# A change to a kernel

A Trainium2 kernel in Tile for eight cores. Each change is traced through the code before it is run; then its result is given, and at the end why.

## The inputs

From the reference program:

~~~python
D_MODEL = 1024
BATCH = 1
SEQ = 1024
DEPTH = 1
GRID_W = 64
CTX_LEN = 256
NA_HEADS = 8
NA_DH = 64
NA_W = NA_HEADS * NA_DH
NA_KH = 8
NA_KW = 16
GDN_HEADS = 4
GDN_DK = 128
GDN_DV = 128
GDN_W = GDN_HEADS * GDN_DV
GDN_QKV_W = 2 * GDN_HEADS * GDN_DK + GDN_W
GDN_CHUNK = 64
CONV_K = 5
ROPE_AXIS_DIM = GDN_DK // 2
ROPE_BASE = 10000.0
EPS = 1e-6
MIX_W = NA_W + GDN_W
IN_WIDTHS = (NA_W, NA_W, NA_W, NA_W, GDN_QKV_W, GDN_W, 2 * GDN_HEADS, 2 * GDN_HEADS)
IN_DIM = sum(IN_WIDTHS)
IN_SPLITS = tuple(int(s) for s in np.cumsum(IN_WIDTHS)[:-1])
kernel_name = 'hybrid_natten_gdn_diffusion_block'
_drawn_inputs = setup_float32
def setup_float32(seed: int = 0) -> dict:
    key = jax.random.key(0)
    ks = jax.random.split(key, 16)
    f32 = jnp.float32
    nrm = lambda kk, shape, s: jax.random.normal(kk, shape, f32) * s
    x = nrm(ks[0], (BATCH, SEQ, D_MODEL), 1.0)
    c = nrm(ks[1], (BATCH, D_MODEL), 1.0)
    ctx = nrm(ks[2], (BATCH, CTX_LEN, D_MODEL), 1.0)
    c_ctx = nrm(ks[3], (D_MODEL,), 1.0)
    w_ada = nrm(ks[4], (DEPTH, D_MODEL, 3 * D_MODEL), 0.5 * D_MODEL ** -0.5)
    b_ada = nrm(ks[5], (DEPTH, 3 * D_MODEL), 0.01)
    g_pre = 1.0 + nrm(ks[6], (DEPTH, D_MODEL), 0.02)
    g_post = 1.0 + nrm(ks[7], (DEPTH, D_MODEL), 0.02)
    w_in = nrm(ks[8], (DEPTH, D_MODEL, IN_DIM), D_MODEL ** -0.5)
    conv_w = nrm(ks[9], (DEPTH, CONV_K, GDN_QKV_W), CONV_K ** -0.5)
    rpb = nrm(ks[10], (DEPTH, NA_HEADS, 2 * NA_KH - 1, 2 * NA_KW - 1), 0.1)
    A_log = jnp.log(jax.random.uniform(ks[11], (DEPTH, 2, GDN_HEADS), f32, 1.0, 16.0))
    dt = jnp.exp(jax.random.uniform(ks[12], (DEPTH, 2, GDN_HEADS), f32,
                                    math.log(1e-3), math.log(1e-1)))
    dt_bias = dt + jnp.log(-jnp.expm1(-dt))
    gdn_norm_w = 1.0 + nrm(ks[13], (DEPTH, GDN_DV), 0.02)
    w_out = nrm(ks[14], (DEPTH, MIX_W, D_MODEL), MIX_W ** -0.5)
    return {'x': x, 'c': c, 'ctx': ctx, 'c_ctx': c_ctx, 'w_ada': w_ada, 'b_ada': b_ada,
            'g_pre': g_pre, 'g_post': g_post, 'w_in': w_in, 'conv_w': conv_w, 'rpb': rpb,
            'A_log': A_log, 'dt_bias': dt_bias, 'gdn_norm_w': gdn_norm_w, 'w_out': w_out}
def setup_float32(seed=0):
    import zlib
    import numpy as np
    out = dict(_drawn_inputs(seed))
    spreads = {}
    factors = {'b_ada': 4.821, 'g_pre': 6.551, 'g_post': 8.0, 'rpb': 8.0, 'gdn_norm_w': 8.0}
    for name, (base, spread) in spreads.items():
        noise = np.random.default_rng([zlib.crc32(name.encode()), seed]).standard_normal(out[name].shape)
        drawn = base * np.exp(spread * noise) if base else spread * noise
        out[name] = jnp.asarray(drawn.astype(out[name].dtype))
    for name, factor in factors.items():
        out[name] = (out[name] * factor).astype(out[name].dtype)
    return out
def setup_inputs():
    return {k: jnp.asarray(v).astype(jnp.bfloat16) for k, v in setup_float32(0).items()}
~~~

## The kernel

This version passes the check below. Parts that the changes do not touch are left out, as marked.

~~~python
import numpy as np
import ml_dtypes
from concourse import mybir
import concourse.bass as bass
from concourse.libnrt import get_dma_mask_from_physical, logical_to_physical_core_id
from concourse.kernels.custom_comms.mesh import (
    tile_mesh_allgather_device,
    tile_mesh_alltoall_device,
)
AF = mybir.ActivationFunctionType
ALU = mybir.AluOpType
AX = mybir.AxisListType
BF = mybir.dt.bfloat16
HF = mybir.dt.float16
F32 = mybir.dt.float32
NEG = -1.0e30
G8 = [list(range(8))]
# ... lines 18 to 24 stand in the diff
    return np.ascontiguousarray(np.asarray(a, np.float32).astype(np.float16))
def _mkap(ap, dims):
    from concourse.ap import AP
    return AP(tensor=ap.tensor, offset=ap.offset, ap=dims)
def _peers(arm):
    base = arm.logical - arm.logical % 8
    def to(r):
        ph = logical_to_physical_core_id(base + r, arm.node_id_4)
        return ph % 8, get_dma_mask_from_physical(int(arm) % 128, ph)
    return arm.logical % 8, to
def _tables():
# ... lines 36 to 42 stand in the diff
            f15[0, s * 5 + k, s * 5 + k] = 1
            f15[1, s * 5 + k, s * 5 + 4 - k] = 1
    t["f15"] = _bf(f15)
    r15 = np.zeros((2, 15, 15), np.float32)
    r15[0] = np.eye(15)
    r15[1] = np.eye(15)[::-1]
    t["r15"] = _bf(r15)
    r31 = np.zeros((2, 31, 31), np.float32)
    r31[0] = np.eye(31)
    r31[1] = np.eye(31)[::-1]
    t["r31"] = _bf(r31)
    tok = np.arange(1024)
    inv = 10000.0 ** (-np.arange(0, 64, 2, dtype=np.float64) / 64)
    ar = (tok // 64)[:, None] * inv[None, :]
# ... lines 57 to 68 stand in the diff
    t["cb"] = _bf(np.concatenate([eye, rev, np.where(j[None, :] >= j[:, None], 0.0, NEG)], 1))
    lm = np.zeros((128, 7, 64), np.float32)
    for l, b in enumerate(LEVELS):
        nb = np.arange(64) // b
        lm[:, l, :] = -1.0 * ((j[:, None] // b) == (2 * nb[None, :] + 1))
    t["ch"] = _hf(np.concatenate([eye, rev, lm.reshape(128, 448)], 1))
    deltas = [(-3, 0), (-2, 0), (-1, 0), (0, 0), (1, 0), (2, 0), (3, 0),
              (-2, 1), (-1, 1), (0, 1), (1, 1), (2, 1)]
    nm = np.zeros((2, 128, 12, 128), np.float32)
    for d in range(2):
        for bi, (dl, mk) in enumerate(deltas):
# ... lines 80 to 83 left out
            cs = np.clip(qc - 8, 0, 48)
            ok = (kc[None, :] >= cs[:, None]) & (kc[None, :] < cs[:, None] + 16)
            if mk:
                dr = 2 * dn + kb[None, :] - qa[:, None]
                ok &= (dr >= -4) & (dr <= 3)
            nm[d, :, bi, :] = np.where(ok, 0.0, NEG)
    t["nmask"] = _bf(nm)
    return t
def kernel(tc, ins, outs):
    nc = tc.nc
    out = outs[0]
    T = _tables()
    D = {k: nc.inline_tensor(v, name="tb_" + k) for k, v in T.items()}
    sy = nc.sync
    pid = sy.partition_id()
    dr = sy.snap(pid % 2)
    hd = sy.snap(pid // 2)
# ... lines 101 to 106 left out
    with ExitStack() as es:
        sb = es.enter_context(tc.sbuf_pool(name="sb", bufs=1))
        ps = es.enter_context(tc.psum_pool(name="ps", bufs=4))
        ps2 = es.enter_context(tc.psum_pool(name="ps2", bufs=2))
        dp = es.enter_context(tc.tile_pool(name="dp", bufs=1, space=bass.MemoryType.DRAM))
        tmp = es.enter_context(tc.sbuf_pool(name="tmp", bufs=1))
        def bank(dt=F32, name="b"):
            return ps.tile([128, 512 if dt == F32 else 1024], dt, name=name, tag="b")
        def t_(shape, dt=HF, name=None, tag=None):
            return sb.tile(shape, dt, name=name, tag=tag or name)
        aq = nc.scalar
# ... lines 118 to 142 stand in the diff
        cwr = t_([15, 128], BF, name="cwr")
        f15 = t_([15, 15], BF, name="f15")
# ... lines 145 to 204 stand in the diff
            nc.gpsimd.tensor_copy(out=Dm[g][:], in_=ident.unsqueeze(1).to_broadcast([128, 5, 128]))
            nc.gpsimd.tensor_copy(out=DT[g][:], in_=ident.unsqueeze(1).to_broadcast([128, 5, 128]))
# ... lines 207 to 309 stand in the diff
        tm = [qn, kn, tv]
        sx = t_([128, 3, 4, 128], name="sx")
        rx = t_([128, 3, 4, 128], name="rx")
        def KN(n):
# ... lines 314 to 319 left out
        def evac(out, in_):
            if ec[0] % 2 == 0:
                nc.scalar.copy(out=out, in_=in_)
# ... lines 323 to 333 stand in the diff
                raw, off = (rawc, n * 128) if n < 2 else (rawx, (n - 2) * 128)
                for tap in range(5):
                    nc.tensor.matmul(pc[:, a * 128:(a + 1) * 128], raw[:, s, off + tap:off + tap + 128], wd[:, s * 5 + tap, :], start=tap == 0, stop=tap == 4)
            ln = len(grp)
            nc.scalar.activation(out=tm[s][:, grp[0]:grp[0] + ln, :], in_=pc[:, 0:ln * 128].rearrange("p (a b) -> p a b", b=128), func=AF.Silu)
        zs = t_([128, 8, 128], name="zs")
        ba = t_([128, 10, 16], F32, name="ba")
        def tokproj(n):
# ... lines 342 to 350 stand in the diff
            nc.vector.tensor_copy(out=Vaug[:, n:n + 2, :], in_=pzv[:, :, 0:64])
        sk = t_([128, 6], F32, name="sk")
        sq = t_([128, 6], F32, name="sq")
        def sumsq(src, dst, lo, hi, mul):
            for n in range(lo, hi):
                jk = tmp.tile([128, 128], HF, name="jk", tag="jk", bufs=2)
                nc.scalar.activation(out=jk[:], in_=src[:, n, :], func=AF.Square, accum_out=dst[:, n:n + 1])
            nc.gpsimd.tensor_scalar(out=dst[:, lo:hi], in0=dst[:, lo:hi], scalar1=mul, scalar2=mul * 1e-6, op0=ALU.mult, op1=ALU.add)
            nc.gpsimd.tensor_tensor(out=dst[:, lo:hi], in0=dst[:, lo:hi], in1=nhalf[:, 0:hi - lo], op=ALU.pow)
        def l2n(src, dst, lo, hi):
            for n in range(lo, hi):
                nc.vector.tensor_scalar(out=src[:, n, :], in0=src[:, n, :], scalar1=dst[:, n:n + 1], scalar2=None, op0=ALU.mult)
        def do_rope(src):
            xv = src[:, 2:6, :]
            r1_ = tmp.tile([128, 4, 128], HF, name="r1_", tag="r1_", bufs=2)
            r2_ = tmp.tile([128, 4, 128], HF, name="r2_", tag="r2_", bufs=2)
            nc.vector.tensor_tensor(out=r1_[:], in0=xv, in1=rope[:, 0, 0:4, :], op=ALU.mult)
            xw = xv.rearrange("p a (x h d) -> p (a x) h d", x=2, h=2)
            sw = rope[:, 1, 0:4, :].rearrange("p a (x h d) -> p (a x) h d", x=2, h=2)
            rw = r2_[:].rearrange("p a (x h d) -> p (a x) h d", x=2, h=2)
            for h in range(2):
                nc.vector.tensor_tensor(out=rw[:, :, h, :], in0=xw[:, :, 1 - h, :], in1=sw[:, :, h, :], op=ALU.mult)
            nc.vector.tensor_tensor(out=xv, in0=r1_[:], in1=r2_[:], op=ALU.add)
        def rev_send(t, src):
            pr = bank(F32, "pr")
            for j in range(4):
                nc.tensor.matmul(pr[:, j * 128:(j + 1) * 128], rev, src[:, 5 - j, :], start=True, stop=True)
            evac(sx[:, t], pr[:].rearrange("p (a b) -> p a b", b=128))
        qa = t_([64, 1024], name="qa")
        ka = t_([64, 1280], name="ka")
# ... lines 381 to 403 stand in the diff
        sumsq(qn, sq, 2, 6, 128.0)
        do_rope(kn)
        do_rope(qn)
# ... lines 407 to 414 left out
        with tc.collective(replica_groups=G8, sems=1, stream="pair", shared_outs=[rx[:]]) as cc:
            for arm in tc.SwitchCoreId([mybir.EngineType.Pool], n=512):
                r, to = _peers(arm)
                pp, mm = to(r ^ 1)
                cc.remote_dma(rx[:], sx[:], remote_sem=cc.sems[0], pid=pp, routing_id=arm.pa.rid, dma_engine_mask=mm)
                cc.wait_inc(cc.sems[0], bin(mm).count("1"), acquire=[rx[:]])
        tokproj(6)
        tokproj(8)
        sumsq(kn, sk, 0, 2, 1.0)
        l2n(kn, sk, 0, 2)
        braw = pt_([128, 10], "braw")
# ... lines 426 to 454 stand in the diff
        nc.tensor.matmul(gp[:, 0:10], tri[:], gg[:], start=True, stop=True)
        nc.tensor.matmul(gp[:, 16:26], ones_f[:], gg[:], start=True, stop=True)
        ngc = pt_([128, 10], "ngc")
        nc.vector.tensor_scalar(out=ngc[:], in0=gp[:, 0:10], scalar1=-1.0, scalar2=None, op0=ALU.mult)
        eg = pt_([128, 10], "eg")
        nc.scalar.activation(out=eg[:], in_=gp[:, 0:10], func=AF.Exp)
        gl = pt_([128, 10], "gl")
        nc.scalar.activation(out=gl[:], in_=gp[:, 16:26], func=AF.Exp)
        ek = pt_([128, 10], "ek")
        nc.vector.tensor_tensor(out=ek[:], in0=gp[:, 16:26], in1=ngc[:], op=ALU.add)
        nc.scalar.activation(out=ek[:], in_=ek[:], func=AF.Exp)
        dec = t_([128, 10, 128], name="dec", tag="xx0")
        for lo, hi in ((0, 4), (4, 8), (8, 10)):
            pd = bank(F32, "pd")
            for n in range(lo, hi):
                o = pd[:, (n - lo) * 128:(n - lo + 1) * 128]
                nc.tensor.matmul(o, gg[:, n:n + 1].to_broadcast([128, 128]), tri[:], start=True, stop=False)
                nc.tensor.matmul(o, identb[:], negm[:], start=False, stop=True)
            for n in range(lo, hi):
                nc.scalar.activation(out=dec[:, n, :], in_=pd[:, (n - lo) * 128:(n - lo + 1) * 128], func=AF.Exp, bias=ngc[:, n:n + 1])
        Bq = t_([128, 12, 128], BF, name="Bq")
        Brv = Brev[:].rearrange("p (d b) c -> p d (b c)", b=2)
        for (lo, hi, src0) in ((0, 4, 0), (4, 7, 4), (7, 11, 1), (11, 12, 5)):
# ... lines 478 to 541 left out
        def na_T(i):
            j0, nk, b0, W = na_geo(i)
            pT = bank(HF, "pTt")
            for a in range(nk + 2):
                nc.tensor.transpose(pT[:, a * 128:(a + 1) * 128], Ps[i][:, a * 128:(a + 1) * 128], ident)
            PT = tmp.tile([128, 896], HF, name="PT", tag="PT", bufs=2)
# ... lines 548 to 552 left out
        def na_O(i):
            j0, nk, b0, W = na_geo(i)
            PT = PTs[i]
            pO = bank(F32, "pO")
            vch = [j0 + a + 2 for a in range(nk)] + [0, 1]
            for a, vc in enumerate(vch):
                nc.tensor.matmul(pO[:, 0:64], PT[:, a * 128:(a + 1) * 128], Vaug[:, vc, :], start=a == 0, stop=a == nk + 1)
            nc.vector.reciprocal(out=rcp[:, i:i + 1], in_=sums[:, i:i + 1])
            nc.vector.scalar_tensor_tensor(out=a2i[:, slot(i), 0:64], in0=pO[:, 0:64].unsqueeze(1), scalar=rcp[:, i:i + 1], in1=zs[:, i:i + 1, 0:64], op0=ALU.mult, op1=ALU.mult)
        def half(ap, b, par):
            return ap.rearrange("p (n t b) -> p t n b", t=2, b=b)[:, par]
        def halves(ap, b, par):
            return ap.rearrange("p a (n t b) -> p t (a n) b", t=2, b=b)[:, par]
        def inv_X(l, b, g):
# ... lines 567 to 587 stand in the diff
        Mt = t_([128, 10, 128], name="Mt")
        QT = t_([128, 10, 128], name="QT")
        def v5(p, lo, hi):
            return p[:, lo * 128:hi * 128].rearrange("p (a b) -> p a b", b=128)
        def yz1(g):
            lo, hi = g * 5, g * 5 + 5
            p1 = ps2.tile([128, 1024], F32, name="p1", tag="na")
            for n in range(lo, hi):
                nc.tensor.matmul(p1[:, (n - lo) * 128:(n - lo + 1) * 128], Dm[g][:, n - lo, :], bkd[:, n, :], start=True, stop=True)
            nc.scalar.copy(out=Yt[:, lo:hi, :], in_=v5(p1, 0, 5))
            lx = max(lo, 2)
            p3 = ps2.tile([128, 1024], F32, name="p3", tag="na")
            for n in range(lx, hi):
                nc.tensor.matmul(p3[:, (n - lo) * 128:(n - lo + 1) * 128], Dm[g][:, n - lo, :], qkT[:, n, :], start=True, stop=True)
            nc.vector.tensor_copy(out=ZT[:, lx:hi, :], in_=v5(p3, lx - lo, 5))
        def yz2(g):
            lo, hi = g * 5, g * 5 + 5
            lx = max(lo, 2)
            p2 = ps2.tile([128, 1024], F32, name="p2", tag="na")
            for n in range(lo, hi):
                nc.tensor.matmul(p2[:, (n - lo) * 128:(n - lo + 1) * 128], nkg[:, n, :], Yt[:, n, :], start=True, stop=True)
            nc.scalar.copy(out=Mt[:, lo:hi, :], in_=v5(p2, 0, 5))
            p4 = ps2.tile([128, 1024], F32, name="p4", tag="na")
            for n in range(lx, hi):
                o = p4[:, (n - lo) * 128:(n - lo + 1) * 128]
                nc.tensor.matmul(o, nkg[:, n, :], ZT[:, n, :], start=True, stop=False)
                nc.tensor.matmul(o, qd[:, n, :], ident, start=False, stop=True)
            nc.vector.tensor_copy(out=QT[:, lx:hi, :], in_=v5(p4, lx - lo, 5))
        St = [t_([128, 128], name=f"St{n}") for n in range(10)]
        def scan(n):
            if n < 9:
                pS = bank(F32, "pS")
                nc.tensor.matmul(pS[:, 0:128], Yt[:, n, :], TV(n), start=True, stop=n == 0)
                if n:
                    nc.tensor.matmul(pS[:, 0:128], Mt[:, n, :], St[n][:], start=False, stop=True)
                    nc.vector.scalar_tensor_tensor(out=St[n + 1][:], in0=St[n][:], scalar=gl[:, n:n + 1], in1=pS[:, 0:128], op0=ALU.mult, op1=ALU.add)
                else:
                    nc.vector.tensor_copy(out=St[n + 1][:], in_=pS[:, 0:128])
            if n >= 2:
                po = bank(F32, "po")
# ... lines 628 to 645 stand in the diff
            mk_AQ(n)
        na_S(1)
        na_T(0)
        fill = []
        for i in range(2, 8):
            fill.append([lambda i=i: na_S(i), lambda i=i: (na_T(i - 1), na_O(i - 2))])
        fill.append([lambda: na_T(7), lambda: (na_O(6), na_O(7))])
        for l, b in enumerate(LEVELS):
# ... lines 654 to 663 left out
        for l, b in enumerate(LEVELS):
# ... lines 665 to 677 left out
        pz = bank(F32, "pgz")
# ... lines 679 to 686 left out
        for h in range(4):
            junk = tmp.tile([128, 1024], BF, name="junk2", tag="junk", bufs=2)
# ... lines 689 to 695 left out
        for m in range(4):
            nc.tensor.transpose(pmx[0:64, m * 128:(m + 1) * 128], a2o[:, 2 * m, 0:64], ident[:])
            nc.tensor.transpose(pmx[64:128, m * 128:(m + 1) * 128], a2o[:, 2 * m + 1, 0:64], rev[:])
        for h in range(4):
            nc.tensor.transpose(pmx[:, (4 + h) * 128:(5 + h) * 128], mg[:, h, :], ident[:])
# ... lines 701 to 703 left out
        py = []
        ssy = pt_([128, 2], "ssy")
        for h in range(2):
            p = bank(F32, "py")
            for m in range(8):
                nc.tensor.matmul(p[:, :], mixT[:, m, :], wout[:, m, h * 512:(h + 1) * 512], start=m == 0, stop=m == 7)
            junk = tmp.tile([128, 1024], BF, name="junk3", tag="junk", bufs=2)
            nc.scalar.activation(out=junk[:, 0:512], in_=p[:, :], func=AF.Square, accum_out=ssy[:, h:h + 1])
            py.append(p)
        rsy = pt_([128, 1], "rsy")
        nc.gpsimd.tensor_tensor(out=rsy[:], in0=ssy[:, 0:1], in1=ssy[:, 1:2], op=ALU.add)
        nc.gpsimd.tensor_scalar(out=rsy[:], in0=rsy[:], scalar1=1.0 / 1024, scalar2=1e-6, op0=ALU.mult, op1=ALU.add)
        nc.gpsimd.tensor_tensor(out=rsy[:], in0=rsy[:], in1=nhalf[:, 0:1], op=ALU.pow)
        res = t_([128, 1024], F32, name="res", tag="wada")
        resb = t_([128, 1024], BF, name="resb")
# ... lines 719 to 725 stand in the diff
~~~

## The check

Each version is built for the chip and then run in the instruction-level simulator with its race detector on. The run must end, and the outputs must be finite and agree with the reference within bounds. A version can fail by a data race, a semaphore race, a deadlock, NaN or inf, wrong values, a read of memory that it has not written, or a refusal by the build. The simulator fills memory that was never written with NaN and refuses most reads of bytes that still belong to an earlier tile. Tile gives a tile its slot at its first write; tiles of one tag take their slots in the order in which the code first writes them, while other ready work may be reordered; a deadlock over slots is found when the kernel is built.

## Change 1, to the kernel above

~~~diff
--- before.py
+++ after.py
@@ -18,7 +18,8 @@
 KSET = [(0, 4), (0, 4), (0, 5), (1, 6), (2, 7), (3, 8), (4, 8), (4, 8)]
 LEVELS = [1, 2, 4, 8, 16, 32, 64]
 def input_shard_spec():
-    return {"w_ada": (None, None, ("core_a", "core_b", "hbm"))}
+    a8 = ("core_a", "core_b", "hbm")
+    return {"w_ada": (None, None, a8), "x": (None, a8, None), "ctx": (None, a8, None)}
 def _bf(a):
     return np.ascontiguousarray(np.asarray(a, np.float32).astype(ml_dtypes.bfloat16))
 def _hf(a):
@@ -36,7 +37,6 @@
     t = {}
     eye = np.eye(128, dtype=np.float32)
     rev = eye[::-1].copy()
-    permt = np.stack([eye, rev])
     f15 = np.zeros((2, 15, 15), np.float32)
     for s in range(3):
         for k in range(5):
@@ -57,12 +57,12 @@
     ac = (tok % 64)[:, None] * inv[None, :]
     C = np.concatenate([np.cos(ar), np.cos(ar), np.cos(ac), np.cos(ac)], 1)
     S = np.concatenate([-np.sin(ar), np.sin(ar), -np.sin(ac), np.sin(ac)], 1)
-    rope = np.zeros((2, 128, 2, 8, 128), np.float32)
+    rope = np.zeros((2, 128, 2, 4, 128), np.float32)
     for d in range(2):
         for n, T in enumerate((C, S)):
             TT = T if d == 0 else T[::-1]
-            rope[d, :, n] = TT.reshape(8, 128, 128).transpose(1, 0, 2)
-    t["dirh"] = _hf(np.concatenate([permt, rope.reshape(2, 128, 2048)], 2))
+            rope[d, :, n] = TT[0:512].reshape(4, 128, 128).transpose(1, 0, 2)
+    t["rope"] = _hf(rope.reshape(2, 128, 1024))
     j = np.arange(128)
     tri = (j[:, None] <= j[None, :]).astype(np.float32)
     t["tri"] = tri
@@ -118,25 +118,20 @@
         pv = t_([48, 128], BF, name="pv")
         aq.dma_start(out=pv[0:8, :], in_=ins["c"][0].rearrange("(k p) -> k p", p=128))
         aq.dma_start(out=pv[8:16, :], in_=ins["c_ctx"].rearrange("(k p) -> k p", p=128))
+        wada = t_([128, 8, 384], BF, name="wada")
+        sy.dma_start(out=wada[:], in_=ins["w_ada"][0].rearrange("(k p) n -> p k n", p=128))
         cb = t_([128, 384], BF, name="cb")
-        sy.dma_start(out=cb[:], in_=D["cb"][:, :])
+        aq.dma_start(out=cb[:], in_=D["cb"][:, :])
         identb, revb, negm = cb[:, 0:128], cb[:, 128:256], cb[:, 256:384]
         aq.dma_start(out=pv[16:40, :], in_=ins["b_ada"][0].rearrange("(k p) -> k p", p=128))
         aq.dma_start(out=pv[40:48, :], in_=ins["g_pre"][0].rearrange("(k p) -> k p", p=128))
-        wada = t_([128, 8, 384], BF, name="wada")
-        sy.dma_start(out=wada[:], in_=ins["w_ada"][0].rearrange("(k p) n -> p k n", p=128))
+        xt = t_([128, 1024], BF, name="xt")
+        sy.dma_start(out=xt[:], in_=ins["x"][0])
+        ct = t_([32, 1024], BF, name="ct")
+        sy.dma_start(out=ct[:], in_=ins["ctx"][0])
         ch = t_([128, 704], name="ch")
         ident, rev = ch[:, 0:128], ch[:, 128:256]
         lmask = ch[:, 256:704].rearrange("p (l c) -> p l c", l=7)
-        dirh = t_([128, 2176], name="dirh")
-        perm = dirh[:, 0:128]
-        rope = dirh[:, 128:2176].rearrange("p (t a c) -> p t a c", t=2, a=8)
-        sy.dma_start(out=dirh[:, 0:128], in_=D["dirh"][bass.ds(dr, 1), :, 0:128].rearrange("o p n -> (o p) n"))
-        xt = []
-        for i in range(2):
-            xi = t_([128, 1024], BF, name=f"xc{i}")
-            sy.dma_start(out=xi[:], in_=ins["ctx"][0, bass.ds(dr * (128 - 256 * i) + 128 * i, 128), :])
-            xt.append(xi)
         sy.dma_start(out=ch[:], in_=D["ch"][:, :])
         wv = ins["w_in"][0].rearrange("(k p) n -> p k n", p=128)
         wg = t_([128, 8, 3, 128], BF, name="wg")
@@ -145,60 +140,177 @@
         r15 = t_([15, 15], BF, name="r15")
         r31 = t_([31, 31], BF, name="r31")
         rpb = t_([15, 31], BF, name="rpb")
+        gpr = t_([8, 128], BF, name="gpr")
         alog = t_([128, 2], BF, name="alog")
-        small = [
-            lambda: [sy.dma_start(out=cwr[s * 5:(s + 1) * 5, :], in_=ins["conv_w"][0, :, bass.ds(hd * 128 + 512 * s, 128)]) for s in range(3)],
-            lambda: sy.dma_start(out=f15[:], in_=D["f15"][bass.ds(dr, 1)].rearrange("o p n -> (o p) n")),
-            lambda: sy.dma_start(out=rpb[:], in_=ins["rpb"][0, bass.ds(pid, 1)].rearrange("o p n -> (o p) n")),
-            lambda: sy.dma_start(out=r15[:], in_=D["r15"][bass.ds(dr, 1)].rearrange("o p n -> (o p) n")),
-            lambda: sy.dma_start(out=r31[:], in_=D["r31"][bass.ds(dr, 1)].rearrange("o p n -> (o p) n")),
-        ]
-        def ldx(i):
-            xi = t_([128, 1024], BF, name=f"xx{i}", tag=f"xx{i}")
-            sy.dma_start(out=xi[:], in_=ins["x"][0, bass.ds(dr * (896 - 256 * i) + 128 * i, 128), :])
-            xt.append(xi)
         def ldg(s):
             sy.dma_start(out=wg[:, :, s, :], in_=wv[:, :, bass.ds(hd * 128 + (2048 + 512 * s), 128)])
-        gpr = t_([8, 128], BF, name="gpr")
-        small.append(lambda: sy.dma_start(out=gpr[:], in_=ins["g_post"][0].rearrange("(k p) -> k p", p=128)))
-        for i in range(8):
-            ldx(i)
-            if i < 6:
-                small[i]()
-        for s in (1, 2, 0):
-            ldg(s)
+        sy.dma_start(out=alog[:, 0:1], in_=ins["A_log"][0].rearrange("d h -> (d h)")[bass.ds(dr * 4 + hd, 1)].partition_broadcast(128))
+        sy.dma_start(out=alog[:, 1:2], in_=ins["dt_bias"][0].rearrange("d h -> (d h)")[bass.ds(dr * 4 + hd, 1)].partition_broadcast(128))
+        ldg(1)
+        for s in range(3):
+            sy.dma_start(out=cwr[s * 5:(s + 1) * 5, :], in_=ins["conv_w"][0, :, bass.ds(hd * 128 + 512 * s, 128)])
+        sy.dma_start(out=f15[:], in_=D["f15"][bass.ds(dr, 1)].rearrange("o p n -> (o p) n"))
+        sy.dma_start(out=gpr[:], in_=ins["g_post"][0].rearrange("(k p) -> k p", p=128))
+        ldg(0)
+        sy.dma_start(out=rpb[:], in_=ins["rpb"][0, bass.ds(pid, 1)].rearrange("o p n -> (o p) n"))
+        sy.dma_start(out=r15[:], in_=D["r15"][bass.ds(dr, 1)].rearrange("o p n -> (o p) n"))
+        sy.dma_start(out=r31[:], in_=D["r31"][bass.ds(dr, 1)].rearrange("o p n -> (o p) n"))
+        ldg(2)
         wqk = t_([128, 8, 128], BF, name="wqk")
         wtm = t_([128, 8, 208], BF, name="wtm")
         sy.dma_start(out=wtm[:, :, 0:64], in_=wv[:, :, bass.ds(pid * 64 + 1024, 64)])
         sy.dma_start(out=wtm[:, :, 64:128], in_=wv[:, :, bass.ds(pid * 64 + 1536, 64)])
         sy.dma_start(out=wtm[:, :, 128:192], in_=wv[:, :, bass.ds(pid * 64 + 3584, 64)])
         sy.dma_start(out=wtm[:, :, 192:208], in_=wv[:, :, 4096:4112])
-        sy.dma_start(out=alog[:, 0:1], in_=ins["A_log"][0].rearrange("d h -> (d h)")[bass.ds(dr * 4 + hd, 1)].partition_broadcast(128))
-        sy.dma_start(out=alog[:, 1:2], in_=ins["dt_bias"][0].rearrange("d h -> (d h)")[bass.ds(dr * 4 + hd, 1)].partition_broadcast(128))
+        ropet = t_([128, 1024], name="ropet")
+        rope = ropet[:].rearrange("p (t a c) -> p t a c", t=2, a=4)
+        sy.dma_start(out=ropet[:], in_=D["rope"][bass.ds(dr, 1)].rearrange("o p n -> (o p) n"))
+        sy.dma_start(out=wqk[:, :, 0:64], in_=wv[:, :, bass.ds(pid * 64, 64)])
+        sy.dma_start(out=wqk[:, :, 64:128], in_=wv[:, :, bass.ds(pid * 64 + 512, 64)])
         tri = t_([128, 128], F32, name="tri")
         sy.dma_start(out=tri[:], in_=D["tri"][:, :])
-        sy.dma_start(out=dirh[:, 128:2176], in_=D["dirh"][bass.ds(dr, 1), :, 128:2176].rearrange("o p n -> (o p) n"))
         nmask = t_([128, 12, 128], BF, name="nmask")
         sy.dma_start(out=nmask[:], in_=D["nmask"][bass.ds(dr, 1)].rearrange("o p a b -> (o p) a b"))
-        sy.dma_start(out=wqk[:, :, 0:64], in_=wv[:, :, bass.ds(pid * 64, 64)])
-        sy.dma_start(out=wqk[:, :, 64:128], in_=wv[:, :, bass.ds(pid * 64 + 512, 64)])
         gnw = t_([128, 128], BF, name="gnw")
         sy.dma_start(out=gnw[:], in_=ins["gdn_norm_w"][0].partition_broadcast(128))
-        xown = t_([128, 1024], BF, name="xown")
-        sy.dma_start(out=xown[:], in_=ins["x"][0, bass.ds(pid * 128, 128), :])
         wout = t_([128, 8, 1024], BF, name="wout")
         sy.dma_start(out=wout[:], in_=ins["w_out"][0].rearrange("(k p) n -> p k n", p=128))
+        ss = t_([128, 4], F32, name="ss")
+        nc.vector.memset(ss[:], 1.0)
         nhalf = t_([128, 16], F32, name="nhalf")
         nc.vector.memset(nhalf[:], -0.5)
+        zpad = t_([1, 640], BF, name="zpad")
+        nc.vector.memset(zpad[:], 0.0)
         ones_b = t_([128, 128], name="ones_b")
         nc.vector.memset(ones_b[:], 1.0)
         ones_f = t_([128, 128], F32, name="ones_f")
         nc.vector.memset(ones_f[:], 1.0)
         Vaug = t_([128, 10, 64], name="Vaug")
         scr = dp.tile([1, 640], BF, name="scr")
-        zpad = t_([1, 640], BF, name="zpad")
-        nc.vector.memset(zpad[:], 0.0)
         nc.gpsimd.dma_start(out=scr[:, :], in_=zpad[:])
+        rawx = t_([128, 3, 516], name="rawx")
+        rawc = t_([128, 3, 260], name="rawc")
+        nc.gpsimd.memset(rawx[:, :, 0:2], 0.0)
+        nc.gpsimd.memset(rawc[:, :, 0:2], 0.0)
+        nc.gpsimd.memset(rawc[:, :, 258:260], 0.0)
+        def pt_(shape, name, dt=F32):
+            return sb.tile(shape, dt, name=name)
+        pvT = bank(BF, "pvT")
+        nc.tensor.transpose(pvT[:, 0:48], pv[:, :], identb[0:48, 0:48])
+        pvs = t_([128, 48], F32, name="pvs")
+        nc.vector.tensor_copy(out=pvs[:], in_=pvT[:, 0:48])
+        th = t_([128, 16], F32, name="th")
+        nc.scalar.activation(out=th[:], in_=pvT[:, 0:16], func=AF.Tanh, scale=0.5)
+        sc = t_([128, 16], name="sc")
+        nc.vector.scalar_tensor_tensor(out=sc[:], in0=th[:], scalar=1.0, in1=pvs[:, 0:16], op0=ALU.add, op1=ALU.mult)
+        mp = bank(F32, "mp")
+        for jb in range(3):
+            for k in range(8):
+                nc.tensor.matmul(mp[:, 2 * jb:2 * jb + 2], wada[:, k, jb * 128:(jb + 1) * 128],
+                                 sc[:].rearrange("p (v k) -> p k v", v=2)[:, k, :], start=k == 0, stop=k == 7)
+        mods = t_([128, 6], F32, name="mods")
+        nc.vector.tensor_scalar(out=mods[:], in0=mp[:, 0:6], scalar1=0.5, scalar2=None, op0=ALU.mult)
+        mall = t_([128, 8, 6], F32, name="mall")
+        tile_mesh_allgather_device(tc, mall[:], mods[:], "R p f -> S p R f", replica_groups=G8)
+        junk = tmp.tile([128, 1024], BF, name="junk", tag="junk")
+        junk2 = tmp.tile([128, 1024], BF, name="junkb", tag="junkb")
+        nc.scalar.activation(out=junk[:, 0:512], in_=xt[:, 0:512], func=AF.Square, accum_out=ss[:, 0:1])
+        nc.vector.scalar_tensor_tensor(out=junk2[:, 0:512], in0=xt[:, 512:1024], scalar=1.0, in1=xt[:, 512:1024],
+                                       op0=ALU.mult, op1=ALU.mult, accum_out=ss[:, 1:2])
+        nc.scalar.activation(out=junk[0:32, 512:1024], in_=ct[:, 0:512], func=AF.Square, accum_out=ss[0:32, 2:3])
+        nc.vector.scalar_tensor_tensor(out=junk2[0:32, 512:1024], in0=ct[:, 512:1024], scalar=1.0, in1=ct[:, 512:1024],
+                                       op0=ALU.mult, op1=ALU.mult, accum_out=ss[0:32, 3:4])
+        rst = t_([128, 2], F32, name="rst")
+        ssv = ss[:].rearrange("p (v h) -> p h v", h=2)
+        nc.vector.tensor_tensor(out=rst[:], in0=ssv[:, 0, :], in1=ssv[:, 1, :], op=ALU.add)
+        nc.vector.tensor_scalar(out=rst[:], in0=rst[:], scalar1=1.0 / 1024, scalar2=1e-6, op0=ALU.mult, op1=ALU.add)
+        nc.gpsimd.tensor_tensor(out=rst[:], in0=rst[:], in1=nhalf[:, 0:2], op=ALU.pow)
+        PdX = t_([128, 256], name="PdX")
+        PdC = t_([32, 64], name="PdC")
+        nc.vector.tensor_scalar(out=PdX[:], in0=ch[:, 0:256], scalar1=rst[:, 0:1], scalar2=None, op0=ALU.mult)
+        nc.vector.tensor_scalar(out=PdC[:, 0:32], in0=ident[0:32, 0:32], scalar1=rst[0:32, 1:2], scalar2=None, op0=ALU.mult)
+        nc.vector.tensor_scalar(out=PdC[:, 32:64], in0=rev[0:32, 96:128], scalar1=rst[0:32, 1:2], scalar2=None, op0=ALU.mult)
+        pX = [ps2.tile([128, 1024], F32, name=f"pX{h}", tag="na") for h in range(2)]
+        pC = bank(F32, "pC")
+        for k in range(8):
+            nc.tensor.matmul(pX[k // 4][:, (k % 4) * 256:(k % 4 + 1) * 256], xt[:, k * 128:(k + 1) * 128], PdX[:], start=True, stop=True)
+        for k in range(8):
+            nc.tensor.matmul(pC[:, k * 64:(k + 1) * 64], ct[:, k * 128:(k + 1) * 128], PdC[:], start=True, stop=True)
+        cwp = bank(F32, "cwp")
+        nc.tensor.matmul(cwp[:, 0:15], cwr[:], f15[:], start=True, stop=True)
+        cw = t_([128, 15], F32, name="cw")
+        r1p = bank(F32, "r1p")
+        nc.tensor.matmul(r1p[0:31, 0:15], rpb[:], r15[:], start=True, stop=True)
+        r1 = t_([31, 15], BF, name="r1")
+        madd = t_([128, 24, 2], F32, name="madd")
+        nc.vector.tensor_tensor(out=madd[:], in0=mall[:].rearrange("p r (j v) -> p (r j) v", v=2),
+                                in1=pvs[:, 16:40].unsqueeze(2).to_broadcast([128, 24, 2]), op=ALU.add)
+        Gm = t_([128, 8, 2], F32, name="Gm")
+        nc.vector.scalar_tensor_tensor(out=Gm[:], in0=madd[:, 8:16, :], scalar=1.0, in1=pvs[:, 40:48].unsqueeze(2).to_broadcast([128, 8, 2]),
+                                       op0=ALU.add, op1=ALU.mult)
+        hs = t_([128, 2, 8, 160], name="hs")
+        for k in range(8):
+            px_ = pX[k // 4][:, (k % 4) * 256:(k % 4 + 1) * 256].rearrange("p (d c) -> p d c", d=2)
+            pc_ = pC[:, k * 64:(k + 1) * 64].rearrange("p (d c) -> p d c", d=2)
+            for v, (src_, lo, hi) in enumerate(((px_, 0, 128), (pc_, 128, 160))):
+                if (k + v) % 2 == 0:
+                    nc.scalar.activation(out=hs[:, :, k, lo:hi], in_=src_, func=AF.Identity,
+                                         scale=Gm[:, k, v:v + 1], bias=madd[:, k, v:v + 1])
+                else:
+                    nc.vector.tensor_scalar(out=hs[:, :, k, lo:hi], in0=src_, scalar1=Gm[:, k, v:v + 1],
+                                            scalar2=madd[:, k, v:v + 1], op0=ALU.mult, op1=ALU.add)
+        hA = t_([128, 4, 8, 160], name="hA")
+        hB = t_([128, 4, 8, 160], name="hB")
+        hAB = (hA, hB)
+        with tc.collective(replica_groups=G8, sems=2, stream="hT", shared_outs=[hA[:], hB[:]]) as cc:
+            for arm in tc.SwitchCoreId([mybir.EngineType.Pool], n=512):
+                r, to = _peers(arm)
+                first = 1 if r >= 4 else 0
+                mask = None
+                for d in (first, 1 - first):
+                    slot_ = r if d == 0 else 7 - r
+                    dst = hAB[slot_ // 4][:, slot_ % 4]
+                    mm = 0xffff
+                    for q in range(d, 8, 2):
+                        mm &= to(q)[1]
+                    mask = mm
+                    cc.remote_dma_fused([bass.RemoteDMATransfer(
+                        dma_engine_mask=mm, src=hs[:, d],
+                        dsts=[bass.Dst(dst, rid=arm.pa.rid, pnc=to(q)[0], write_sem=cc.sems[slot_ // 4].sem) for q in range(d, 8, 2)])])
+                n_ = 4 * bin(mask).count("1")
+                cc.wait_inc(cc.sems[0], n_, acquire=[hA[:]])
+                cc.wait_inc(cc.sems[1], n_, acquire=[hB[:]])
+        nc.vector.tensor_copy(out=cw[:], in_=cwp[:, 0:15])
+        nc.vector.tensor_copy(out=r1[:], in_=r1p[0:31, 0:15])
+        r2p = bank(F32, "r2p")
+        nc.tensor.matmul(r2p[0:15, 0:31], r1[:], r31[:], start=True, stop=True)
+        r2 = t_([15, 31], BF, name="r2")
+        nc.vector.tensor_copy(out=r2[:], in_=r2p[0:15, 0:31])
+        wd = t_([128, 15, 128], name="wd")
+        for a in (5, 6, 7, 8, 9, 0, 1, 2, 3, 4, 10, 11, 12, 13, 14):
+            nc.vector.tensor_scalar(out=wd[:, a, :], in0=ident, scalar1=cw[:, a:a + 1], scalar2=None, op0=ALU.mult)
+        al = pt_([128, 2], "al")
+        nc.vector.tensor_copy(out=al[:], in_=alog[:])
+        eA = pt_([128, 1], "eA")
+        nc.scalar.activation(out=eA[:], in_=al[:, 0:1], func=AF.Exp)
+        gpp = bank(BF, "gpp")
+        nc.tensor.transpose(gpp[:, 0:8], gpr[:], identb[0:8, 0:8])
+        ggc = pt_([128, 8], "ggc")
+        nc.vector.tensor_tensor(out=ggc[:], in0=gpp[:, 0:8], in1=madd[:, 16:24, 0], op=ALU.mult)
+        gdg = t_([128, 8, 128], name="gdg")
+        for k in range(8):
+            nc.vector.tensor_scalar(out=gdg[:, k, :], in0=ident[:], scalar1=ggc[:, k:k + 1], scalar2=None, op0=ALU.mult)
+        grow = t_([128, 1024], F32, name="grow")
+        for h in range(2):
+            pg = bank(F32, "pg")
+            nc.tensor.matmul(pg[:, :], ones_b[:], gdg[:, 4 * h:4 * h + 4, :].rearrange("p a b -> p (a b)"), start=True, stop=True)
+            nc.vector.tensor_copy(out=grow[:, h * 512:(h + 1) * 512], in_=pg[:, :])
+        nc.gpsimd.dma_start(out=scr[0, 48:48 + 465].rearrange("(a b) -> a b", a=15), in_=r2[:])
+        Brev = t_([128, 14, 64], BF, name="Brev")
+        for a2 in range(2):
+            off = 48 + (-6 - (1 - a2) + 7) * 31 + (0 - 63 + 15)
+            src = _mkap(scr[0, off:off + 1], [[1, 64], [31, 14], [1, 64]])
+            nc.gpsimd.dma_start(out=Brev[a2 * 64:(a2 + 1) * 64, :, :], in_=src)
         Dm = [t_([128, 5, 128], name=f"Dm{g}") for g in range(2)]
         DT = [t_([128, 5, 128], name=f"DT{g}") for g in range(2)]
         for g in range(2):
@@ -207,103 +319,6 @@
         lm5 = t_([128, 7, 5, 64], name="lm5")
         for l in range(7):
             nc.gpsimd.tensor_copy(out=lm5[:, l], in_=lmask[:, l:l + 1, :].to_broadcast([128, 5, 64]))
-        pvT = bank(BF, "pvT")
-        nc.tensor.transpose(pvT[:, 0:48], pv[:, :], identb[0:48, 0:48])
-        pvs = t_([128, 48], F32, name="pvs")
-        nc.vector.tensor_copy(out=pvs[:], in_=pvT[:, 0:48])
-        sc = t_([128, 16], name="sc")
-        nc.scalar.activation(out=sc[:], in_=pvT[:, 0:16], func=AF.Silu)
-        mp = bank(F32, "mp")
-        for jb in range(3):
-            for k in range(8):
-                nc.tensor.matmul(mp[:, 2 * jb:2 * jb + 2], wada[:, k, jb * 128:(jb + 1) * 128],
-                                 sc[:].rearrange("p (v k) -> p k v", v=2)[:, k, :], start=k == 0, stop=k == 7)
-        mods = t_([128, 6], F32, name="mods")
-        nc.vector.tensor_copy(out=mods[:], in_=mp[:, 0:6])
-        mall = t_([128, 8, 6], F32, name="mall")
-        tile_mesh_allgather_device(tc, mall[:], mods[:], "R p f -> S p R f", replica_groups=G8)
-        madd = t_([128, 24, 2], F32, name="madd")
-        nc.vector.tensor_tensor(out=madd[:], in0=mall[:].rearrange("p r (j v) -> p (r j) v", v=2),
-                                in1=pvs[:, 16:40].unsqueeze(2).to_broadcast([128, 24, 2]), op=ALU.add)
-        Gm = t_([128, 8, 2], F32, name="Gm")
-        nc.vector.tensor_scalar(out=Gm[:], in0=madd[:, 8:16, :], scalar1=1.0, scalar2=None, op0=ALU.add)
-        nc.vector.tensor_tensor(out=Gm[:], in0=Gm[:], in1=pvs[:, 40:48].unsqueeze(2).to_broadcast([128, 8, 2]), op=ALU.mult)
-        def pt_(shape, name, dt=F32):
-            return sb.tile(shape, dt, name=name)
-        cwp = bank(F32, "cwp")
-        nc.tensor.matmul(cwp[:, 0:15], cwr[:], f15[:], start=True, stop=True)
-        cw = t_([128, 15], F32, name="cw")
-        nc.vector.tensor_copy(out=cw[:], in_=cwp[:, 0:15])
-        r1p = bank(F32, "r1p")
-        nc.tensor.matmul(r1p[0:31, 0:15], rpb[:], r15[:], start=True, stop=True)
-        r1 = t_([31, 15], BF, name="r1")
-        nc.vector.tensor_copy(out=r1[:], in_=r1p[0:31, 0:15])
-        r2p = bank(F32, "r2p")
-        nc.tensor.matmul(r2p[0:15, 0:31], r1[:], r31[:], start=True, stop=True)
-        r2 = t_([15, 31], BF, name="r2")
-        nc.vector.tensor_copy(out=r2[:], in_=r2p[0:15, 0:31])
-        rawx = t_([128, 3, 516], name="rawx")
-        rawc = t_([128, 3, 260], name="rawc")
-        nc.gpsimd.memset(rawx[:, :, 0:2], 0.0)
-        nc.gpsimd.memset(rawc[:, :, 0:2], 0.0)
-        nc.gpsimd.memset(rawc[:, :, 258:260], 0.0)
-        ss = t_([128, 16], F32, name="ss")
-        rst = t_([128, 16], F32, name="rst")
-        Pd = t_([128, 10, 128], name="Pd")
-        wd = t_([128, 15, 128], name="wd")
-        hTt = t_([128, 8, 1280], name="hTt")
-        hT = [hTt[:, k, :] for k in range(8)]
-        GRP3 = ((0, 1), (2, 3, 4, 5), (6, 7, 8, 9))
-        cnt = [0]
-        def x_stats(grp):
-            lo, hi = grp[0], grp[-1] + 1
-            for i in grp:
-                junk = tmp.tile([128, 1024], BF, name="junk", tag="junk", bufs=2)
-                if i % 2 == 0:
-                    nc.scalar.activation(out=junk[:], in_=xt[i][:], func=AF.Square, accum_out=ss[:, i:i + 1])
-                else:
-                    nc.vector.scalar_tensor_tensor(out=junk[:], in0=xt[i][:], scalar=1.0, in1=xt[i][:],
-                                                   op0=ALU.mult, op1=ALU.mult, accum_out=ss[:, i:i + 1])
-            nc.gpsimd.tensor_scalar(out=rst[:, lo:hi], in0=ss[:, lo:hi], scalar1=1.0 / 1024, scalar2=1e-6,
-                                    op0=ALU.mult, op1=ALU.add)
-            nc.gpsimd.tensor_tensor(out=rst[:, lo:hi], in0=rst[:, lo:hi], in1=nhalf[:, 0:hi - lo], op=ALU.pow)
-        def x_pd(grp):
-            for i in grp:
-                nc.vector.tensor_scalar(out=Pd[:, i, :], in0=perm, scalar1=rst[:, i:i + 1], scalar2=None, op0=ALU.mult)
-        def x_T(grp):
-            v = 1 if grp[0] == 0 else 0
-            col = 1024 if v else (grp[0] - 2) * 128
-            for k in range(8):
-                pt = bank(F32, "pt")
-                n = len(grp) * 128
-                for a, i in enumerate(grp):
-                    nc.tensor.matmul(pt[:, a * 128:(a + 1) * 128], xt[i][:, k * 128:(k + 1) * 128], Pd[:, i, :], start=True, stop=True)
-                if cnt[0] % 2 == 0:
-                    nc.scalar.activation(out=hT[k][:, col:col + n], in_=pt[:, 0:n], func=AF.Identity,
-                                         scale=Gm[:, k, v:v + 1], bias=madd[:, k, v:v + 1])
-                else:
-                    nc.vector.tensor_scalar(out=hT[k][:, col:col + n], in0=pt[:, 0:n], scalar1=Gm[:, k, v:v + 1],
-                                            scalar2=madd[:, k, v:v + 1], op0=ALU.mult, op1=ALU.add)
-                cnt[0] += 1
-        x_stats(GRP3[0])
-        x_pd(GRP3[0])
-        x_stats(GRP3[1])
-        x_pd(GRP3[1])
-        x_T(GRP3[0])
-        x_stats(GRP3[2])
-        x_T(GRP3[1])
-        x_pd(GRP3[2])
-        x_T(GRP3[2])
-        nc.gpsimd.dma_start(out=scr[0, 48:48 + 465].rearrange("(a b) -> a b", a=15), in_=r2[:])
-        Brev = t_([128, 14, 64], BF, name="Brev")
-        for a2 in range(2):
-            off = 48 + (-6 - (1 - a2) + 7) * 31 + (0 - 63 + 15)
-            src = _mkap(scr[0, off:off + 1], [[1, 64], [31, 14], [1, 64]])
-            nc.gpsimd.dma_start(out=Brev[a2 * 64:(a2 + 1) * 64, :, :], in_=src)
-        for a in (5, 6, 7, 8, 9):
-            nc.gpsimd.tensor_scalar(out=wd[:, a, :], in0=ident, scalar1=cw[:, a:a + 1], scalar2=None, op0=ALU.mult)
-        for a in (0, 1, 2, 3, 4, 10, 11, 12, 13, 14):
-            nc.vector.tensor_scalar(out=wd[:, a, :], in0=ident, scalar1=cw[:, a:a + 1], scalar2=None, op0=ALU.mult)
         kn = t_([128, 6, 128], name="kn")
         qn = t_([128, 6, 128], name="qn")
         tv = t_([128, 6, 128], name="tv")
@@ -323,11 +338,16 @@
             else:
                 nc.vector.tensor_copy(out=out, in_=in_)
             ec[0] += 1
-        def proj(s, c0, n, dst):
+        def proj_x(s, dst):
             pj = bank(F32, "pj")
             for k in range(8):
-                nc.tensor.matmul(pj[:, 0:n], wg[:, k, s, :], hT[k][:, c0:c0 + n], start=k == 0, stop=k == 7)
-            evac(dst, pj[:, 0:n])
+                nc.tensor.matmul(pj[:].rearrange("p (a b) -> p a b", b=128), wg[:, k, s, :], hA[:, :, k, 0:128], start=k == 0, stop=k == 7)
+            evac(dst, pj[:])
+        def proj_c(s, dst):
+            pj = bank(F32, "pj")
+            for k in range(8):
+                nc.tensor.matmul(pj[:, 0:256], wg[:, k, s, :], hc[:, k, :], start=k == 0, stop=k == 7)
+            evac(dst, pj[:, 0:256])
         def conv(s, grp):
             pc = bank(F32, "pc")
             for a, n in enumerate(grp):
@@ -342,9 +362,12 @@
             pz = bank(F32, "pz")
             pzv = pz[:, 0:416].rearrange("p (a c) -> p a c", a=2)
             for a in range(2):
-                col = (1024 + (n + a) * 128) if n < 2 else (n + a - 2) * 128
                 for k in range(8):
-                    nc.tensor.matmul(pz[:, a * 208:(a + 1) * 208], hT[k][:, col:col + 128], wtm[:, k, :], start=k == 0, stop=k == 7)
+                    if n < 2:
+                        h = hc[:, k, (n + a) * 128:(n + a + 1) * 128]
+                    else:
+                        h = (hA, hB)[(n + a - 2) // 4][:, (n + a - 2) % 4, k, 0:128]
+                    nc.tensor.matmul(pz[:, a * 208:(a + 1) * 208], h, wtm[:, k, :], start=k == 0, stop=k == 7)
             if n >= 2:
                 nc.scalar.activation(out=zs[:, n - 2:n, :], in_=pzv[:, :, 64:192], func=AF.Silu)
             nc.vector.tensor_copy(out=ba[:, n:n + 2, :], in_=pzv[:, :, 192:208])
@@ -381,23 +404,30 @@
         def na_proj(g):
             n = 512 if g < 2 else 256
             pj = bank(F32, "pj")
-            for k in range(8):
-                nc.tensor.matmul(pj[:, 0:n], wqk[:, k, :], hT[k][:, g * 512:g * 512 + n], start=k == 0, stop=k == 7)
+            if g < 2:
+                for k in range(8):
+                    nc.tensor.matmul(pj[:].rearrange("p (a b) -> p a b", b=128), wqk[:, k, :], (hA, hB)[g][:, :, k, 0:128], start=k == 0, stop=k == 7)
+            else:
+                for k in range(8):
+                    nc.tensor.matmul(pj[:, 0:256], wqk[:, k, :], hc[:, k, :], start=k == 0, stop=k == 7)
             if g < 2:
                 nc.scalar.mul(out=qa[:, g * 512:g * 512 + n], in_=pj[0:64, 0:n], mul=0.125)
             nc.vector.tensor_copy(out=ka[:, g * 512:g * 512 + n], in_=pj[64:128, 0:n])
-        proj(1, 1024, 256, rawc[:, 1, 2:258])
-        proj(2, 1024, 256, rawc[:, 2, 2:258])
+        hc = t_([128, 8, 256], name="hc")
         for s in (1, 0, 2):
-            proj(s, 0, 512, rawx[:, s, 2:514])
+            proj_x(s, rawx[:, s, 2:514])
+        for a in range(2):
+            nc.vector.tensor_copy(out=hc[:, :, a * 128:(a + 1) * 128].rearrange("p k (s c) -> p s k c", c=32), in_=hAB[a][:, :, :, 128:160])
         ph = bank(F32, "ph")
         for s in range(3):
             for k in range(8):
-                nc.tensor.matmul(ph[:, 2 * s:2 * s + 2], wg[:, k, s, :], hT[k][:, 512:514], start=k == 0, stop=k == 7)
+                nc.tensor.matmul(ph[:, 2 * s:2 * s + 2], wg[:, k, s, :], hB[:, 0, k, 0:2], start=k == 0, stop=k == 7)
         nc.vector.tensor_copy(out=rawx[:, :, 514:516], in_=ph[:, 0:6].rearrange("p (s t) -> p s t", t=2))
         conv(1, (2, 3, 4, 5))
         conv(0, (2, 3, 4, 5))
         conv(2, (2, 3, 4, 5))
+        proj_c(1, rawc[:, 1, 2:258])
+        proj_c(2, rawc[:, 2, 2:258])
         conv(1, (0, 1))
         conv(2, (0, 1))
         sumsq(kn, sk, 2, 6, 1.0)
@@ -426,29 +456,17 @@
         araw = pt_([128, 10], "araw")
         nc.vector.tensor_copy(out=braw[:].unsqueeze(2), in_=ba[:, :, bass.ds(bcol, 1)])
         nc.vector.tensor_scalar(out=araw[:].unsqueeze(2), in0=ba[:, :, bass.ds(bcol + 8, 1)], scalar1=1.0, scalar2=None, op0=ALU.mult)
-        al = pt_([128, 2], "al")
-        nc.vector.tensor_copy(out=al[:], in_=alog[:])
-        nc.vector.tensor_scalar(out=araw[:], in0=araw[:], scalar1=al[:, 1:2], scalar2=None, op0=ALU.add)
         beta = pt_([128, 10], "beta")
         nc.scalar.activation(out=beta[:], in_=braw[:], func=AF.Tanh, scale=0.5)
         nc.vector.tensor_scalar(out=beta[:], in0=beta[:], scalar1=0.5, scalar2=0.5, op0=ALU.mult, op1=ALU.add)
-        dumm = pt_([128, 1], "dumm")
-        nc.scalar.activation(out=dumm[:], in_=ones_f[:, 0:1], func=AF.Ln)
+        sp = pt_([128, 10], "sp")
+        nc.scalar.activation(out=sp[:], in_=araw[:], func=AF.Softplus, bias=al[:, 1:2])
         for g in range(3):
             na_proj(g)
-        Xm = t_([128, 7, 10, 128], name="Xm", tag="hTt")
-        for l in range(7):
-            nc.gpsimd.memset(Xm[:, l], 0.0)
-        aneg = pt_([128, 10], "aneg")
-        nc.vector.tensor_scalar(out=aneg[:], in0=araw[:], scalar1=-1.0, scalar2=None, op0=ALU.mult)
-        nc.vector.tensor_tensor(out=aneg[:], in0=aneg[:], in1=araw[:], op=ALU.min)
-        eA = pt_([128, 1], "eA")
-        nc.scalar.activation(out=eA[:], in_=al[:, 0:1], func=AF.Exp)
-        sp = pt_([128, 10], "sp")
-        nc.scalar.activation(out=sp[:], in_=aneg[:], func=AF.Exp)
-        nc.scalar.activation(out=sp[:], in_=sp[:], func=AF.Ln, bias=1.0)
-        nc.vector.tensor_scalar(out=araw[:], in0=araw[:], scalar1=0.0, scalar2=None, op0=ALU.max)
-        nc.vector.tensor_tensor(out=sp[:], in0=sp[:], in1=araw[:], op=ALU.add)
+        Xm = [t_([128, 7, 5, 128], name=f"Xm{g}", tag="hA hB".split()[g]) for g in range(2)]
+        for g in range(2):
+            for l in range(7):
+                nc.gpsimd.memset(Xm[g][:, l], 0.0)
         gg = pt_([128, 10], "gg")
         nc.vector.tensor_scalar(out=gg[:], in0=sp[:], scalar1=eA[:, 0:1], scalar2=-1.0, op0=ALU.mult, op1=ALU.mult)
         gp = bank(F32, "gp")
@@ -567,21 +585,21 @@
             px = bank(F32, "px")
             for a in range(5):
                 nc.tensor.matmul(px[:, a * 64:(a + 1) * 64].rearrange("p (n b) -> p n b", b=b), AQ[:, g * 5 + a, 0, :], half(Dm[g][:, a, :], b, 0), start=True, stop=True)
-            nc.vector.tensor_tensor(out=halves(Xm[:, l, g * 5:(g + 1) * 5, :], b, 0), in0=px[:, 0:320].rearrange("p (n b) -> p n b", b=b),
+            nc.vector.tensor_tensor(out=halves(Xm[g][:, l], b, 0), in0=px[:, 0:320].rearrange("p (n b) -> p n b", b=b),
                                     in1=lm5[:, l].rearrange("p a (n b) -> p (a n) b", b=b), op=ALU.mult)
         def inv_D(l, b, g):
             pd = bank(F32, "pdd")
             nc.tensor.matmul(pd[:, 0:320].rearrange("p (n b) -> p n b", b=b), ident, halves(Dm[g][:], b, 0), start=True, stop=False)
             for a in range(5):
                 o = pd[:, a * 64:(a + 1) * 64].rearrange("p (n b) -> p n b", b=b)
-                nc.tensor.matmul(o, DT[g][:, a, :], half(Xm[:, l, g * 5 + a, :], b, 0), start=False, stop=a == 4)
+                nc.tensor.matmul(o, DT[g][:, a, :], half(Xm[g][:, l, a, :], b, 0), start=False, stop=a == 4)
             nc.scalar.copy(out=halves(Dm[g][:], b, 0), in_=pd[:, 0:320].rearrange("p (n b) -> p n b", b=b))
             if l < 6:
                 pe = bank(F32, "pe")
                 nc.tensor.matmul(pe[:, 0:320].rearrange("p (n b) -> p n b", b=b), ident, halves(DT[g][:], b, 1), start=True, stop=False)
                 for a in range(5):
                     o = pe[:, a * 64:(a + 1) * 64].rearrange("p (n b) -> p n b", b=b)
-                    nc.tensor.matmul(o, Xm[:, l, g * 5 + a, :], half(DT[g][:, a, :], b, 1), start=False, stop=a == 4)
+                    nc.tensor.matmul(o, Xm[g][:, l, a, :], half(DT[g][:, a, :], b, 1), start=False, stop=a == 4)
                 nc.vector.tensor_copy(out=halves(DT[g][:], b, 1), in_=pe[:, 0:320].rearrange("p (n b) -> p n b", b=b))
         Yt = t_([128, 10, 128], name="Yt")
         ZT = t_([128, 10, 128], name="ZT")
@@ -628,18 +646,6 @@
                 nc.tensor.matmul(po[:, 0:128], ZT[:, n, :], TV(n), start=True, stop=False)
                 nc.tensor.matmul(po[:, 0:128], QT[:, n, :], St[n][:], start=False, stop=True)
                 nc.scalar.copy(out=a2i[:, bass.ds(dr_a * (7 - 2 * (n - 2)) + n - 2, 1), 64:192], in_=po[:, 0:128].unsqueeze(1))
-        gpp = bank(BF, "gpp")
-        nc.tensor.transpose(gpp[:, 0:8], gpr[:], identb[0:8, 0:8])
-        ggc = pt_([128, 8], "ggc")
-        nc.vector.tensor_tensor(out=ggc[:], in0=gpp[:, 0:8], in1=madd[:, 16:24, 0], op=ALU.mult)
-        gdg = t_([128, 8, 128], name="gdg")
-        for k in range(8):
-            nc.gpsimd.tensor_scalar(out=gdg[:, k, :], in0=ident[:], scalar1=ggc[:, k:k + 1], scalar2=None, op0=ALU.mult)
-        grow = t_([128, 1024], F32, name="grow")
-        for h in range(2):
-            pg = bank(F32, "pg")
-            nc.tensor.matmul(pg[:, :], ones_b[:], gdg[:, 4 * h:4 * h + 4, :].rearrange("p a b -> p (a b)"), start=True, stop=True)
-            nc.vector.tensor_copy(out=grow[:, h * 512:(h + 1) * 512], in_=pg[:, :])
         na_S(0)
         tr(0, 5)
         for n in range(5):
@@ -719,7 +725,7 @@
         for h in range(2):
             cs = slice(h * 512, (h + 1) * 512)
             nc.vector.scalar_tensor_tensor(out=res[:, cs], in0=py[h][:, :], scalar=rsy[:, 0:1], in1=grow[:, cs], op0=ALU.mult, op1=ALU.mult)
-            nc.vector.tensor_tensor(out=resb[:, cs], in0=res[:, cs], in1=xown[:, cs], op=ALU.add)
-        fin = t_([128, 8, 1024], BF, name="fin", tag="hTt")
+            nc.vector.tensor_tensor(out=resb[:, cs], in0=res[:, cs], in1=xt[:, cs], op=ALU.add)
+        fin = t_([128, 8, 1024], BF, name="fin")
         tile_mesh_allgather_device(tc, fin[:], resb[:], "R p f -> S p R f", replica_groups=G8)
         nc.sync.dma_start(out=out[0].rearrange("(r p) f -> p r f", p=128), in_=fin[:])
~~~

### Trace

1. The hunks in order, without judgement.
- `input_shard_spec` also shards `x` and `ctx` on the sequence axis.
- `_tables` drops `permt` and `dirh`; `rope` covers four token blocks.
- Loads: `xt` [128,1024] and `ct` [32,1024] replace the ten `xc`/`xx` tiles and `xown`; loads are reordered and `cb` goes to `aq`.
- Setup: SiLU through Tanh, local statistics, `PdX`/`PdC`, PSUM tiles `pX` (tag `na`) and `pC` (tag `b`), `hs`, a new collective `hT` with two semaphores into `hA`/`hB`. `wd`, `al`, `eA`, `gpp`, `gdg`, `grow` move earlier.
- The old setup and `x_T` go.
- `proj` becomes `proj_x`/`proj_c`; `tokproj` and `na_proj` read `hA`, `hB`, `hc`.
- Softplus replaces Exp and Ln; `Xm` becomes two tiles on tags `hA`, `hB`, with new indices in `inv_X`/`inv_D`.
- The `gpp` block leaves its late place; the final add uses `xt`; `fin` gets its own tag.

2. Are the local shapes right? 1024/8 = 128 rows of `x`, 256/8 = 32 of `ctx`, matching `xt` and `ct`. The old `xown` was `pid * 128`, and `w_ada` already uses this axis order with `mall` gathered by rank. So shard r is token block r, and `xt` replaces `xown` in the final add.

3. Modulation: `sc` = (tanh(v/2)+1)·v and `mods` = 0.5·mp, which is the SiLU product. `pvs` is SBUF, and `th` reads PSUM on ScalarE, which is legal. `Gm` = (madd+1)·g_pre, as before.

4. Statistics. `ss` is set to 1.0 first, so rows 32..127 of columns 2 and 3 are written before the full-width add reads them. With `"p (v h) -> p h v"`, column = 2v+h: `ssv[:, 0, :]` is columns 0 and 2, `ssv[:, 1, :]` is 1 and 3. Thus `rst[:,0]` is x and `rst[:,1]` is ctx. `nhalf` is filled before the pow.

5. Is the reversed ctx selector correct? `rev[i, 127-i]` = 1; for i = 0 the slice `rev[0:32, 96:128]` has its one at j = 31, for i = 31 at j = 0. That is a 32-reversal starting at partition 0, as `ct` does.

6. PSUM. `pX[h]` is 1024 fp32, two banks; k = 0,1 fill one bank, k = 2,3 the next. `pC` is 8·64 = 512 fp32, one bank. Each matmul has start and stop together, so the Trainium skill's PSUM page rule that a start clears the whole bank's bits, not its data, loses no partial sum. ScalarE (k=0) and VectorE (k=1) read the same bank; these are ordinary tracked tile accesses, not hand-synchronised ones, and Tile serialises same-bank pairs.

7. Can tag `b` (4 slots) deadlock? Order of first writes: pvT, mp, pC, cwp, r1p, r2p, gpp, pg, pg. r1p needs only pvT's readers `pvs` and `th`. mp is released by `mods`, and pC by the `hs` evacuation, which waits for `mall`. cwp is released by the `cw` copy, written before gpp's consumers, and r1p by `r1`. None of these releases depends on a later bank. `pX` takes both `na` slots and `hs` releases them.

8. `hs` for k = 0: output `hs[:, :, 0, 0:128]` is [128,2,128], source the same; ctx is [128,2,32]. Every d, k, column pair is filled over k = 0..7 and v = 0,1: 160 columns.

9. The collective. r = 0: first d = 0, slot 0 → hA[0], to q = 0,2,4,6; then d = 1, slot 7 → hB[3], to q = 1,3,5,7. r = 3: hA[3], then slot 4 → hB[0]. r = 7: first = 1, slot 0 → hA[0] to the odd cores, then slot 7 → hB[3] to the even ones. An even receiver therefore gets ranks 0..3 in hA and 4..7 in hB; an odd one gets 7,6,5,4 in hA and 3..0 in hB. No cell is written twice and none is missing.

10. Do the counts meet? Each semaphore receives four transfers and the wait is 4·popcount(mask). A total over all four senders cannot be met by three of them if each contributes popcount(mask). That requires masks of equal population for every sender and both d; `mask` keeps only the last `mm`. `get_dma_mask_from_physical` is not printed, so this stays an assumption. The pair exchange also counts a receiver's own mask for the sender's increments, which shows equality only for a pair. Self-delivery (q = r) rests on the fused call as well. This is the largest open risk.

11. Consumption. Pool waits carry `acquire=[hA[:]]` and `acquire=[hB[:]]`, so TensorE reads follow the tile dependencies. `proj_x` reads `hA[:, :, k, 0:128]`, 4·128 = 512 columns into one bank. `ph` takes tokens 512, 513 from `hB[:, 0, k, 0:2]`. `tokproj(6)`: n+a-2 = 4,5 → hB slots 0,1; `tokproj(8)`: slots 2,3; n = 2: hA 0,1.

12. `hc`: a = 0 writes columns 0..127 from hA slots 0..3, 32 each, a = 1 the rest from hB. Odd cores hold slots and tokens reversed, so position slot·32 is the reversed context. It is filled before `proj_c`, and before the printed `tokproj` calls; the lines at 407 to 414 also follow it.

13. RoPE keeps the first 512 rows of the direction's order; `do_rope` reads only `0:4`.

14. `Xm[g]` is 7·5·128·2 = 8960 bytes against 10240 for hA. Its memsets follow the last printed readers (`na_proj`, `tokproj(8)`, `hc`), so the slot release waits on them. `Xm[g][:, l]` is [128,5,128], the former slice's shape. Tag `xx0` now belongs to `dec` alone.

15. Does Softplus compute the same? It is softplus(araw + al[:,1]), formerly max(z,0)+ln(1+exp(-|z|)). `al` and `eA` are defined earlier under those names. The Trainium skill does not say whether a Softplus table exists in a set, so the build could refuse it.

16. `junk` is first made with the pool's one buffer, later on the same tag with `bufs=2`. Whether the builder objects is not shown. The two early writes touch disjoint partition and column ranges.

17. `scr` is zeroed, then written from `r2`, then read for `Brev`, in the old order. `ggc`, and through it `grow`, reads `madd` after its write. Space grows through `fin` and `hs` and shrinks by the dropped x tiles; the total cannot be formed from the printed lines.

18. Weighing: no printed line yields a wrong value, an unwritten read or a slot cycle. The riskiest new access is the read of `hA`/`hB`, closed by the two `cc.wait_inc(..., acquire=...)` lines provided masks agree. Remaining risks are the mask count, the Softplus table, and the tag's buffer count. A pass is forecast.

Verdict before the run: it passes the check (chance of passing: 68 in 100).

### Result

The version was refused by the build.

~~~text
AssertionError: In a pool, same tags must have the same bufs, align_bytes and offset, but bufs 2 != 1 or align_bytes 32 != 32 or offset None != None for junk
~~~

## Trying a fix

Step 16 named this fault. In pool `tmp`, the new `junk` takes the default of 1 buffer, while `junk2` and `junk3` ask tag "junk" for 2. The alignments agree at 32. The first tile has to ask for 2; `junkb` has a single printed use.

~~~diff
--- before.py
+++ after.py
@@ -213,5 +213,5 @@
         mall = t_([128, 8, 6], F32, name="mall")
         tile_mesh_allgather_device(tc, mall[:], mods[:], "R p f -> S p R f", replica_groups=G8)
-        junk = tmp.tile([128, 1024], BF, name="junk", tag="junk")
+        junk = tmp.tile([128, 1024], BF, name="junk", tag="junk", bufs=2)
         junk2 = tmp.tile([128, 1024], BF, name="junkb", tag="junkb")
         nc.scalar.activation(out=junk[:, 0:512], in_=xt[:, 0:512], func=AF.Square, accum_out=ss[:, 0:1])
~~~

All printed users of tag "junk" now ask for 2 buffers, so the refusal should go. The tag held two tiles of 2048 bytes per partition before the change too, so the patch adds no new kind of space. The refusal may have hidden faults: the Softplus table, the fused transfers' mask counts with delivery to the sender itself, and the SBUF total with `fin` apart. The odds lean slightly towards a pass. Chance of passing: 62 in 100.

The patched version passed the check.

The pass confirms that the differing count caused the refusal; Softplus and the transfer counts also went through the check, though the patched version was not run on a chip. The patch cures the fault for the check and takes back none of the change. Giving the early tile a tag of its own would be another place to mend, at the cost of more space; no run tested it.

## Why change 1 failed

One tag in one pool takes one buffer count, and the builder stops at the first disagreement. The rule comes from the message. Before the change every printed use of the tag, the one in `x_stats` included, stated `bufs=2`; the change removed that use and wrote a new one that falls back on the pool's default.

On a chip. The build refuses this version, so no program exists and nothing reaches a chip.

The trace in hindsight. Step 16 found the place but left it open: "Whether the builder objects is not shown." Step 18 then listed it last among the remaining risks. The printed code showed that the change broke a uniform setting, and a tag shares one set of slots, so two counts for it cannot both hold. That should have ranked above the mask count.

Step 16 is also wrong that the two early writes touch disjoint partition ranges: in each tile only the columns, `0:512` and `512:1024`, are disjoint, while partitions `0:32` lie within the 128 of the other write. That slip has no part in the refusal.

Step 10 called the mask count the largest open risk. The patched version keeps those lines and passed, so the announced counts were met there; the pass does not show the masks themselves. Step 15's Softplus doubt is likewise answered for the build and the simulator.

Step 11 speaks of "Pool waits". By default `cc.wait_inc` executes nothing; it makes this core's later accesses to the buffers in `acquire=` wait for the count. The conclusion about the reads of `hA` and `hB` stands.

To carry over. When a change adds or rewrites a tile on an existing tag, compare its explicit or default `bufs` with every other use of that tag in the same pool; a different count is refused by the build. By the message the same holds for `align_bytes` and `offset`.
